# Conditioned block: gated mixer, convolution beside latent attention, then feed-forward network

A Trainium2 kernel in Tile, and a series of changes to it. Each change is traced through the code, then its result is given.

Weights are loaded by `nc.sync` into `st` tiles, and `split` cuts each into a high part on the scalar engine and a low part on the vector engine; `w()` hands these pairs out in the order in which `schedule` and `schedule2` queued them. `mm3` multiplies split operands with three matmuls that accumulate in PSUM, and its `pass_time` advances background generators, such as the 31-tap convolution, between matmuls. `H` holds the current activations as eight 128-row blocks; in `attention` the convolution branch refills blocks 0 to 3 and the heads refill blocks 4 to 7, and `phase_wo` projects all eight through `w_o`. Every phase has its own `p_f` pool, and tiles of one tag share that tag's slots. Dependencies are tracked per tile in code order and turned into semaphores, and a slot passes on only after the last reader of its tile.

## The inputs

The reference program's inputs, by name, type and shape:

~~~text
x: float32 [1, 512, 1024]
c: float32 [1, 1024]
norm_pre_w: float32 [1, 1024]
ada_w: float32 [1, 1024, 3072]
ada_b: float32 [1, 3072]
w_in: float32 [1, 1024, 6144]
pool_w: float32 [1, 4, 256, 256]
pool_scale: float32 [1, 1024]
hgrn_lower_bounds: float32 [1, 1024]
hgrn_norm_w: float32 [1, 128]
w_out: float32 [1, 2048, 1024]
norm_post_w: float32 [1, 1024]
c_2: float32 [1, 1024]
ctx_2: float32 [1, 256, 1024]
c_ctx_2: float32 [1024]
w_ada_2: float32 [1, 1024, 6144]
b_ada_2: float32 [1, 6144]
w_in_2: float32 [1, 1024, 1696]
conv_dw_w_2: float32 [1, 31, 512]
conv_dw_b_2: float32 [1, 512]
conv_ln_g_2: float32 [1, 512]
conv_ln_b_2: float32 [1, 512]
q_norm_g_2: float32 [1, 384]
w_uq_2: float32 [1, 384, 768]
kv_norm_g_2: float32 [1, 256]
w_ukv_2: float32 [1, 256, 1024]
w_o_2: float32 [1, 1024, 1024]
b_o_2: float32 [1, 1024]
ln1_g_2: float32 [1, 1024]
ln1_b_2: float32 [1, 1024]
w_up_2: float32 [1, 1024, 5632]
ffn_dw_w_2: float32 [1, 3, 5632]
ffn_dw_b_2: float32 [1, 5632]
w_down_2: float32 [1, 2816, 1024]
b_down_2: float32 [1, 1024]
ln2_g_2: float32 [1, 1024]
ln2_b_2: float32 [1, 1024]
~~~

## The kernel

This version passes the check below. Parts that the changes do not touch are left out, as marked.

~~~python
import concourse.bass as bass
import concourse.tile as tile
from concourse import mybir
F32 = mybir.dt.float32
F32R = mybir.dt.float32r
U8 = mybir.dt.uint8
AF = mybir.ActivationFunctionType
ALU = mybir.AluOpType
AX = mybir.AxisListType
PSUM = bass.MemoryType.PSUM
S = 512
D = 1024
P = 128
KD = D // P
NT = S // P
HEADS = 8
CTX = 256
NCT = CTX // P
NKT = NCT + NT
QL = 384
KVL = 256
DFF = 2816
NFF = DFF // P
CONVK = 31
PADC = 16
VPW = 15 + S + 15
POOLW = (2, 4, 8, 16)
PADP = 16
EPS = 1e-6
LN_EPS = 1e-5
ALPHA = float(2.0 ** 0.25)
SM_SCALE = float(96.0 ** -0.5)
OUT_ORDER = (4, 5, 6, 0, 1, 2, 3, 7)
LEVELS = (1, 2, 4, 8, 16, 32, 64)
COLS = {}
def _cols(name, n, _at=[0]):
    COLS[name] = (_at[0], n)
    _at[0] += n
    return _at[0]
for _n, _k in (("c", 8), ("c2", 8), ("cc", 8), ("npw", 8), ("ab", 24), ("lbp", 8), ("hnw", 1),
               ("psc", 8), ("b2", 48), ("cw", 4 * CONVK), ("cb", 4), ("clg", 4), ("clb", 4),
               ("qg", 3), ("kg", 2), ("l1g", 8), ("l1b", 8), ("fw", 3 * 2 * NFF), ("fb", 2 * NFF)):
    NCOL = _cols(_n, _k)
ROWS = ("ab_gate", "npost", "b2_g1", "b2_g2", "b_o", "l1g", "l1b", "b_down", "l2g", "l2b")
class Kern:
    def __init__(self, tc, a):
        self.tc, self.nc, self.a = tc, tc.nc, a
        self.items, self.emitted, self.subs, self.taken = [], 0, [], 0
        self.LA = 2
        self.bg, self.turn, self.width = [], 0, 1
        self.spent, self.period = 0.0, 1.3
        self.slots, self.unfinished, self.age = {}, [], 99
    def stage(self, ap):
        n = ap.shape[-1]
        p = self.stages[self.emitted % len(self.stages)]
        st = p.tile([P, 2048], F32, tag="st", bufs=2, name=f"st{self.emitted}")
        self.nc.sync.dma_start(st[:, :n], ap)
        return st
    def add_w(self, ap, sub, where="ring"):
        self.items.append(("w", ap, sub, where))
    def add_fn(self, *fns):
        self.items += [("fn", fn) for fn in fns]
    def emit_next(self):
# ... lines 64 to 74 left out
        for j in range(ap.shape[-1] // sub):
            hi = pool.tile([P, 1024], F32R, tag=tag, bufs=bufs, name=f"wh{i}_{j}")
            lo = pool.tile([P, 1024], F32R, tag=tag, bufs=bufs, name=f"wl{i}_{j}")
            self.split(hi[:, :sub], lo[:, :sub], st[:, j * sub:(j + 1) * sub])
            self.subs.append((hi, lo))
    def ahead(self, n):
        while len(self.subs) < self.taken + n and self.emitted < len(self.items):
            self.emit_next()
    def fns(self):
        while self.emitted < len(self.items) and self.items[self.emitted][0] == "fn":
            self.emit_next()
        self.finish()
    def w(self, la=None):
        self.ahead(1 + (self.LA if la is None else la))
        r = self.subs[self.taken]
        self.subs[self.taken] = None
        self.taken += 1
        return r
    def tick(self):
        if self.bg:
            g = self.bg[self.turn % min(self.width, len(self.bg))]
            self.turn += 1
            if next(g, self) is self:
                self.bg.remove(g)
    def drain(self, n=0):
        while len(self.bg) > n:
            self.tick()
    def pass_time(self, t):
        self.spent += t
        while self.spent >= self.period:
            self.spent -= self.period
            self.tick()
    def mm3(self, out, L, R, first, last):
        mm = self.nc.tensor.matmul
        mm(out, L[0], R[0], start=first, stop=False)
        mm(out, L[0], R[1], start=False, stop=False)
        mm(out, L[1], R[0], start=False, stop=last)
        self.pass_time(out.shape[-1] * (0.65 / 512))
    def ps(self, name):
        return self.p_ps.tile([P, 512], F32, tag="ps", name=name)
    def pz(self, name):
        return self.p_ps.tile([P, 512], F32, tag="z", name=name)
    def small(self, tag, name, n=1):
        return self.p_small.tile([P, n], F32, tag=tag, name=name)
    def col(self, name, i=0, n=1):
        o = COLS[name][0] + i
        return self.cols[:, o:o + n]
    def row(self, t, name, tag=None, bufs=1):
        if tag is not None:
            t = t.tile([P, D], F32, tag=tag, bufs=bufs, name=f"row_{name}")
        i = ROWS.index(name)
        self.nc.sync.dma_start(t, self.a["rows"][i:i + 1, :].to_broadcast([P, D]))
        return t
    def split(self, hi, lo, src):
        self.nc.scalar.activation(hi, src, AF.Copy)
        self.nc.vector.tensor_tensor(lo, src, hi.bitcast(F32), ALU.subtract)
    def rstd(self, out, ssq, scale, eps, n=1):
        self.nc.vector.tensor_scalar(out, ssq, scale, eps, ALU.mult, ALU.add)
        self.nc.gpsimd.tensor_tensor(out, out, self.mhalf[:, :n], ALU.pow)
    def bn(self, name):
        return self.small("bn", f"bn_{name}", 12)
    def ln_scale(self, name, st, n):
        mv = self.small("mv", f"mv_{name}", 2)
        self.nc.vector.bn_aggr(mv, st[:, :6 * n])
        rs = self.small("rs", f"rs_{name}")
        self.rstd(rs, mv[:, 1:2], 1.0, LN_EPS)
        return mv[:, 0:1], rs
    def ln_apply(self, name, dst, src, mean, rs):
        nm = self.small("nm", f"nm_{name}")
        self.nc.vector.tensor_scalar(nm, mean, rs, -1.0, ALU.mult, ALU.mult)
        self.nc.scalar.activation(dst, src, AF.Identity, bias=nm, scale=rs)
    def ln_apply2(self, name, t, mean, rs):
        self.nc.vector.tensor_scalar(t[:, :512], t[:, :512], mean, rs, ALU.subtract, ALU.mult)
        self.ln_apply(name, t[:, 512:], t[:, 512:], mean, rs)
    def stats(self, st, i, src):
        self.nc.vector.bn_stats(st[:, 6 * i:6 * i + 6], src)
    def ada_sum(self, name, ap, cvec):
        nc = self.nc
        st = self.stage(ap).rearrange("p (k n) -> p k n", k=KD)
        acc = [self.p_small.tile([P, 256], F32, tag="acc", bufs=3, name=f"acc_{name}_{ci}") for ci in range(len(cvec))]
# ... lines 155 to 160 left out
    def finish(self, keep=0, age=0):
        u = self.unfinished
        while u and (sum(x[0] for x in u) > keep or u[0][1] <= self.emitted - age):
            u.pop(0)[2]()
# ... lines 165 to 178 left out
    def ada_pair(self, name, ap, use):
        nc = self.nc
        state = {}
        def half(h):
            st = self.stage(ap[h]).rearrange("p (k n) -> p k n", k=4)
            if h == 0:
                state["acc"] = self.p_f.tile([P, 512], F32, tag="accp", bufs=2, name=f"acc_{name}")
            acc = state["acc"]
            for kk in range(4):
                k = 4 * h + kk
                if k == 0:
                    nc.vector.tensor_scalar(acc, st[:, kk, :], self.cs[:, k:k + 1], None, ALU.mult)
                else:
                    nc.vector.scalar_tensor_tensor(acc, st[:, kk, :], self.cs[:, k:k + 1], acc, ALU.mult, ALU.add)
        def end():
            pt = self.ps(f"pc_{name}")
            for j in range(4):
                nc.tensor.matmul(pt[:, j:j + 1], state["acc"][:, j * P:(j + 1) * P], self.ones[:, 0:1], start=True, stop=True)
            use(pt)
# ... lines 198 to 202 left out
            def end():
                pt = self.ps(f"pb_{name}")
                self.nc.tensor.matmul(pt[:, :256], self.ones, acc, start=True, stop=True)
                use(pt[:, :256])
            self.unfinished.append((1, self.emitted, end))
        return fn
    def build(self):
        tc, nc, a = self.tc, self.nc, self.a
        from contextlib import ExitStack
        def pool(name, stack, space=None, bufs=1):
            kw = {} if space is None else {"space": space}
            return stack.enter_context(tc.tile_pool(name=name, bufs=bufs, reuse_waits="tile", **kw))
        with ExitStack() as es:
            self.p_const = pool("const", es)
            self.p_small = pool("small", es, bufs=4)
            self.p_stage = pool("stage", es)
            self.p_ring = pool("ring", es)
            self.p_H = pool("H", es)
            self.slots["ring"] = (self.p_ring, "wr", 6)
            self.constants()
            with ExitStack() as s1:
                self.p_ps = pool("psA", s1, PSUM, 4)
                with ExitStack() as s2:
                    self.p_mix = pool("mix", s2)
                    self.slots["mix"] = (self.p_mix, "mx", 14)
                    self.mix = [None] * 16
                    with ExitStack() as s3:
                        self.p_f = pool("p0", s3)
                        self.stages = [self.p_stage, self.p_f]
                        z6 = self.start()
                    self.stages = [self.p_stage]
                    with ExitStack() as s3:
                        self.p_f = pool("p1", s3)
                        self.mixer(z6)
                    self.p_f = pool("p1o", s2)
                    self.slots["hx"] = (self.p_f, "hx", 4)
                    cn = self.phase_wout()
                s3 = es.enter_context(ExitStack())
                self.p_2 = pool("p2", s3)
                with ExitStack() as s4:
                    self.p_f = pool("p2i", s4)
                    q3 = self.phase2_in(cn)
            with ExitStack() as s1:
                self.p_ps = pool("psB", s1, PSUM, 2)
                self.p_ps2 = pool("psB2", s1, PSUM, 3)
                with ExitStack() as s4:
                    self.p_f = pool("p2a", s4)
                    self.attention(*q3)
            s3.close()
            self.p_ps = pool("psC", es, PSUM, 4)
            with ExitStack() as s4:
                self.p_f = pool("p3", s4)
                self.slots["wx"] = (self.p_f, "wx", 8)
                up = self.phase_wo()
            self.p_f = pool("p4", es)
            self.phase_ffn(up)
    def constants(self):
        nc, a, pc = self.nc, self.a, self.p_const
        self.cols = pc.tile([P, NCOL], F32, name="cols")
        nc.sync.dma_start(self.cols, a["cols"])
        self.ident = pc.tile([P, P], F32, name="ident")
        nc.sync.dma_start(self.ident, a["ident"])
        self.ones = pc.tile([P, P], F32, name="ones")
        nc.vector.memset(self.ones, 1.0)
        self.mhalf = pc.tile([P, 4], F32, name="mhalf")
        nc.vector.memset(self.mhalf, -0.5)
        self.mask = pc.tile([P, len(LEVELS), 256], U8, name="mask")
        self.rc = pc.tile([P, 4, 16], F32, name="rc")
        self.cosn = pc.tile([P, NT, 16], F32, name="cosn")
        self.sinn = pc.tile([P, NT, 16], F32, name="sinn")
        self.krs = pc.tile([P, NKT, 32], F32, name="krs")
        self.H = self.p_H.tile([P, KD, 2, S], F32R, name="H")
        self.g1 = self.p_H.tile([P, D], F32, name="g1")
        self.g2 = self.p_H.tile([P, D], F32, name="g2")
        self.scr = [[nc.dram_tensor(f"scr{i}_{m}", [P, D], F32, kind="Internal").ap() for m in range(NT)] for i in range(2)]
    def late_constants(self):
        nc, a = self.nc, self.a
        st = self.p_stage.tile([P, 2048], F32, tag="st", bufs=2, name="maskf")
# ... lines 281 to 286 left out
    def schedule(self):
        nc, a, pc = self.nc, self.a, self.p_const
        A = self.A = pc.tile([P, 8], F32, name="A")
        B = self.B = pc.tile([P, 8], F32, name="B")
        self.A1 = pc.tile([P, 2, 16], F32, name="A1")
        self.A3 = pc.tile([P, 16], F32, name="A3")
        b1 = pc.tile([P, 8], F32, name="b1")
        b21 = pc.tile([P, 16], F32, name="b21")
# ... lines 295 to 298 left out
        def use_ada1(j):
            def use(pt):
                for i in range(2):
                    k = 2 * j + i
                    nc.scalar.activation(A[:, k:k + 1], pt[:, 2 * i:2 * i + 1], AF.Identity, bias=b1[:, k:k + 1], scale=self.col("npw", k))
                    nc.scalar.activation(B[:, k:k + 1], pt[:, 2 * i + 1:2 * i + 2], AF.Identity, bias=self.col("ab", k))
            return use
        def use_sc1(k):
            def use(ci, sc, sh):
                ts(self.A1[:, ci, k:k + 1], sc, b21[:, k:k + 1], None, ALU.add)
                ts(self.A1[:, ci, 8 + k:9 + k], sh, self.col("b2", k), None, ALU.add)
            return use
# ... lines 311 to 318 left out
        def use_gate(j):
            def use(pt):
                g = self.gw[:, j * 256:(j + 1) * 256]
                nc.vector.tensor_tensor(g, pt, g, ALU.add)
                nc.vector.tensor_tensor(g, g, self.row_np[:, j * 256:(j + 1) * 256], ALU.mult)
            return use
        def use_g(which, j):
            def use(pt):
                g = (self.g1 if which == 1 else self.g2)[:, j * 256:(j + 1) * 256]
                nc.vector.tensor_tensor(g, pt, g, ALU.add)
            return use
# ... lines 330 to 338 left out
        for j in range(4):
            self.add_fn(*ad1[j][0])
            self.add_w(a["w_in0"][j], 768, "mix" if j < 3 else "ring")
        self.add_fn(self.late_constants)
        fill = [f for p in zip(ads1, ads2) for f in p]
        for j in range(3, 24):
            self.add_w(wi[j - 3], 1024)
            if fill:
                self.add_fn(fill.pop(0))
            if j >= 17 and j % 2 == 1:
                self.add_w(a["pool_w"][(j - 17) // 2], 512)
                self.add_fn(adg1[(j - 17) // 2])
        for j in range(8):
            self.add_w(a["w_out"][j], 1024, "ring" if j < 7 else "mix")
            if 1 <= j < 5:
                self.add_fn(adg[j - 1])
        self.add_w(a["w_kv2"][:, :1728], 864, "mix")
        self.add_w(a["w_kv2"][:, 1728:], 576)
        self.add_w(a["w_u2"][0], 1024)
        self.add_w(a["w_u2"][1], 1024)
        self.add_w(a["w_ukv"], 1024)
        for j in range(2):
            self.add_w(a["w_cq2"][j], 768)
        for j in range(2, 4):
            self.add_w(a["w_u2"][j], 1024)
        self.add_w(a["w_uq"][:, 0:1536], 768)
        self.add_w(a["w_uq"][:, 1536:2304], 768)
        self.adg2 = adg2
    def schedule2(self):
        a = self.a
        for j in range(4):
            self.add_w(a["w_o"][j], 1024, "ring" if j < 3 else "wx")
        for j in range(22):
            self.add_w(a["w_up"][j], 1024, "wx" if j < 1 else "ring")
            if 4 <= j < 8:
                self.add_fn(self.adg2[j - 4])
        for n in range(2):
            for j in range(6):
                u = a["w_down"][n * 6 + j]
                self.add_w(u if j < 5 else u[:, :1024], 1024)
    def start(self):
        nc, a, pc, pf, H = self.nc, self.a, self.p_const, self.p_f, self.H
        self.cs = pc.tile([P, 24], F32, name="cs")
        nc.scalar.activation(self.cs, self.col("c", 0, 24), AF.Sigmoid)
        nc.vector.tensor_tensor(self.cs, self.cs, self.col("c", 0, 24), ALU.mult)
        lb = self.lb = pc.tile([P, 8], F32, name="lb")
        oml = self.oml = pc.tile([P, 8], F32, name="oml")
        lt = pc.tile([P, 3, 8], F32, name="lt")
        lp = self.col("lbp", 0, 8)
        nc.vector.tensor_tensor(lt[:, 0, :], lp, lp, ALU.subtract)
        nc.scalar.activation(lt[:, 1, :], lt[:, 0, :], AF.Exp)
# ... lines 390 to 395 left out
        for m in range(NT):
            if m == 3:
                self.emit_next()
            t = pf.tile([P, D], F32, tag="x", bufs=4, name=f"x{m}")
# ... lines 400 to 403 left out
        ssq = pc.tile([P, 8], F32, name="ssq")
        for m in range(NT):
            for j in range(2):
                sq = pf.tile([P, S], F32, tag="sq", name=f"sq{m}_{j}")
# ... lines 408 to 418 left out
        def take_x(n):
            for k in range(len(xT), n):
                t = pf.tile([P, S], F32, tag="xT", bufs=8, name=f"xTs{k}")
                nc.scalar.activation(t, pts[k], AF.Copy)
                xT.append(t)
        for j in range(-1, 4):
            if j < 3:
                take_x(2)
                self.ad1_end[j + 1]()
                for k in (2 * j + 2, 2 * j + 3):
                    hf = pf.tile([P, S], F32, tag="hf", bufs=2, name=f"hf{k}")
# ... lines 430 to 444 left out
    def fi(self, name, n=S):
        return self.p_f.tile([P, PADP + S], F32, tag="fi", bufs=8, name=name)[:, :n]
    def fh(self, name, n=S):
        return self.p_f.tile([P, PADP + S], F32, tag="fh", bufs=8, name=name)[:, :n]
    def kq(self, name):
        return self.p_f.tile([P, S], F32, tag="kq", bufs=4, name=name)
    def ztile(self, name, psum=None):
        w, H = self.w(), self.H
        z = (psum or self.pz)(f"z_{name}")
        for k in range(KD):
            self.mm3(z, [t[:, k * P:(k + 1) * P] for t in w], (H[:, k, 0, :], H[:, k, 1, :]), k == 0, k == KD - 1)
        return z
    def zhalves(self, names):
        H = self.H
        ws = [self.w(0) for _ in names]
        zs = [self.pz(f"z_{n}") for n in names]
        def half(i, m):
            ms = slice(m * 256, (m + 1) * 256)
            for k in range(KD):
                self.mm3(zs[i][:, ms], [t[:, k * P:(k + 1) * P] for t in ws[i]], (H[:, k, 0, ms], H[:, k, 1, ms]), k == 0, k == KD - 1)
        return zs, half
    def take_f(self, h, z):
        f = self.fi(f"f{h}")
        self.nc.scalar.activation(f, z, AF.Sigmoid)
        self.nc.scalar.activation(f, f, AF.Identity, bias=self.lb[:, h:h + 1], scale=self.oml[:, h:h + 1])
        return f
    def take_q(self, h, z):
        q = self.fi(f"q{h}")
        self.nc.scalar.activation(q, z, AF.Copy)
        return q
    def take_g(self, name, z):
        g = self.fi(f"g{name}")
        self.nc.scalar.activation(g, z, AF.Sigmoid)
        self.nc.vector.tensor_tensor(g, z, g, ALU.mult)
        return g
    def put_mix(self, i, src):
        if i in (6, 7):
            hi, lo = self.H[:, i, 0, :], self.H[:, i, 1, :]
        else:
            t = self.p_mix.tile([P, 1024], F32R, tag="mx", bufs=14, name=f"mix{i}")
# ... lines 485 to 560 left out
    def mixer(self, z6):
        nc, pf, H = self.nc, self.p_f, self.H
        V = self.Vm = [pf.tile([P, D], F32, tag="V", bufs=NT, name=f"V{m}") for m in range(NT)]
# ... lines 564 to 574 left out
        def fqg(h):
            f = self.take_f(h, self.ztile(f"f{h}"))
            q = self.take_q(h, self.ztile(f"q{h}"))
            return self.head(h, f, q, self.take_g(f"h{h}", self.ztile(f"g{h}")))
# ... lines 579 to 591 left out
    def pool_branch(self):
        nc, pf = self.nc, self.p_f
        self.row(self.g1, "b2_g1")
        L = PADP + S
        for g in range(4):
# ... lines 597 to 607 left out
            for k in range(2):
# ... lines 609 to 618 left out
                dr = pf.tile([P, 2, S], F32R, tag="dr", name=f"dr{g}_{k}")
# ... lines 620 to 626 left out
    def to_H(self, name, ms, src, A, B, dst=None):
# ... lines 628 to 631 left out
        for b in range(KD // nk):
            pt = self.ps(f"tH_{name}{ms[0]}_{b}")
            hf = self.p_f.tile([P, S], F32, tag="hf", bufs=2, name=f"hf_{name}{ms[0]}_{b}")
# ... lines 635 to 650 left out
        def part(pt, w, s, m):
            for kk in range(2):
                k = 2 * s + kk
                self.mm3(pt, lhs(k, m), [t[:, kk * 512:(kk + 1) * 512] for t in w], k == 0, k == nk - 1)
# ... lines 655 to 672 left out
    def phase_wout(self):
        nc, a, pf, H = self.nc, self.a, self.p_f, self.H
        tt, stt = nc.vector.tensor_tensor, nc.vector.scalar_tensor_tensor
        gw = self.gw = pf.tile([P, D], F32, tag="gw", name="gw")
        self.row(gw, "ab_gate")
        self.row_np = self.row(pf, "npost", "rown")
        hc = [pf.tile([P, 2, 2, CTX], F32R, tag="hx", bufs=4, name=f"hc{k}") for k in range(4)]
        for i in range(NCT):
            t = pf.tile([P, D], F32, tag="cx", bufs=2, name=f"cx{i}")
# ... lines 682 to 687 left out
        ssy = self.p_const.tile([P, 2, NT], F32, name="ssy")
        def half0(left):
            out = []
            for m in range(NT):
                y = pf.tile([P, S], F32, tag="yl", bufs=4, name=f"yl{m}")
# ... lines 693 to 697 left out
        def lhs(k, m):
            return [t[:, m * P:(m + 1) * P] for t in self.mix[korder[k]]]
        ys = []
        def beside(m, i):
            if (m, i) == (3, 2):
                T([0, 1])
        def T(m):
            self.to_H("n", m, [ys[i] for i in m], self.A1[:, 0, 0:8], self.A1[:, 0, 8:16])
        for m, yl, yr in self.proj_N("wo1", lhs, 16, half0, 4, 3, beside):
            xt = pf.tile([P, D], F32, tag="cx", bufs=2, name=f"xr{m}")
            nc.sync.dma_start(xt, a["x"][m * P:(m + 1) * P, :])
            y = pf.tile([P, D], F32, tag="y", bufs=3, name=f"y{m}")
# ... lines 710 to 730 left out
        def latent(m):
            pt = self.pz(f"ckl{m}")
            for k in range(KD):
                self.mm3(pt[:, :288], (H[:, k, 0, m * P:(m + 1) * P], H[:, k, 1, m * P:(m + 1) * P]),
                         [t[:, k % 3 * 288:k % 3 * 288 + 288] for t in wk[k // 3]], k == 0, k == KD - 1)
            cn.append(self.kv_norm("l", m, pt, NCT + m))
# ... lines 737 to 743 left out
    def kv_norm(self, name, i, pt, at):
        nc = self.nc
        ss = self.small("rs", f"ssk{name}{i}")
        t = self.p_f.tile([P, KVL], F32, tag="ck", bufs=4, name=f"cn{name}{i}")
# ... lines 748 to 751 left out
        return t
    def kv_T(self, name, cn, out):
        for k in range(2):
            pT = self.ps(f"ckT{name}{k}")
            for i, t in enumerate(cn):
                self.nc.tensor.transpose(pT[:, i * P:(i + 1) * P], t[:, k * P:(k + 1) * P], self.ident)
            self.nc.scalar.activation(out[k], pT[:, :len(cn) * P], AF.Copy, scale=self.col("kg", k))
    def kv_proj(self, lhs):
        nc, pf = self.nc, self.p_f
        wk, wv = self.w(0), self.w()
        pend = None
        for i in range(NKT):
            pk = self.pz(f"pkk{i}")
            for k in range(2):
                self.mm3(pk, lhs(k, i), [t[:, k * 512:(k + 1) * 512] for t in wk], k == 0, k == 1)
            kn = pf.tile([P, HEADS, 96], F32, tag="kn", bufs=2, name=f"kn{i}")
            nc.scalar.activation(kn[:, :, 0:64], pk.rearrange("p (h d) -> p h d", h=HEADS), AF.Copy)
            nc.gpsimd.tensor_copy(kn[:, :, 64:96], self.krs[:, i:i + 1, :].to_broadcast([P, HEADS, 32]))
            pv = self.pz(f"pv{i}")
            for k in range(2):
                self.mm3(pv, lhs(k, i), [t[:, k * 512:(k + 1) * 512] for t in wv], k == 0, k == 1)
            nc.scalar.activation(self.V[i], pv, AF.Copy)
            if pend is not None:
                self.heads_T(*pend)
            pend = (f"k{i}", kn, self.KT, i)
        return pend
    def heads_T(self, name, src, dst, c):
        nc = self.nc
        for g in range(2):
            pt = self.ps(f"hT_{name}_{g}")
            for h in range(4):
                nc.tensor.transpose(pt[:96, h * P:(h + 1) * P], src[:, 4 * g + h, :], self.ident)
            o = dst[:96, 4 * g:4 * g + 4, c * P:(c + 1) * P]
            nc.scalar.activation(o, pt[:96, :].rearrange("p (h t) -> p h t", h=4), AF.Copy)
    def rope(self, name, v, cos, sin, shape):
        ts = [self.p_f.tile([P] + shape, F32, tag="rp", bufs=4, name=f"rp{name}{i}") for i in range(4)]
        x1, x2 = v[:, :, 0:16], v[:, :, 16:32]
        tt = self.nc.gpsimd.tensor_tensor
        tt(ts[0], x1, cos, ALU.mult)
        tt(ts[1], x2, sin, ALU.mult)
        tt(ts[2], x2, cos, ALU.mult)
        tt(ts[3], x1, sin, ALU.mult)
        tt(x1, ts[0], ts[1], ALU.subtract)
        tt(x2, ts[2], ts[3], ALU.add)
    def gate(self, j, za, zg):
        nc, pf, p2 = self.nc, self.p_f, self.p_2
        vp = p2.tile([P, VPW], F32, tag="vp", bufs=4, name=f"vp{j}")
        nc.vector.memset(vp[:, 0:15], 0.0)
        nc.vector.memset(vp[:, 15 + S:], 0.0)
        sg = pf.tile([P, S], F32, tag="hf", bufs=2, name=f"usg{j}")
        nc.scalar.activation(sg, zg, AF.Sigmoid)
        nc.vector.tensor_tensor(vp[:, 15:15 + S], za, sg, ALU.mult)
        ca = p2.tile([P, S], F32, tag="ca", bufs=4, name=f"ca{j}")
        self.vp.append(vp)
        self.ca.append(ca)
        self.bg.append(self.conv(j, vp, ca))
    def conv(self, j, vp, ca):
        nc = self.nc
        o = j * CONVK
        nc.scalar.activation(ca, vp[:, 0:S], AF.Identity, bias=self.col("cb", j), scale=self.col("cw", o))
        for t in range(1, CONVK):
            nc.vector.scalar_tensor_tensor(ca, vp[:, t:t + S], self.col("cw", o + t), ca, ALU.mult, ALU.add)
            yield
    def conv_rows(self):
        nc = self.nc
        self.yn = []
        for m in range(NT):
            pt = self.ps(f"cvt{m}")
            for j in range(4):
                nc.tensor.transpose(pt[:, j * P:(j + 1) * P], self.ca[j][:, m * P:(m + 1) * P], self.ident)
            yield
            st = self.bn(f"cv{m}")
            self.stats(st, 0, pt)
            t = self.vp[m][:, :S]
            self.ln_apply(f"cv{m}", t, pt, *self.ln_scale(f"cv{m}", st, 1))
            self.yn.append(t)
            yield
    def conv_out(self, j):
        nc, H = self.nc, self.H
        pt = self.ps(f"cvb{j}")
        for m in range(NT):
            nc.tensor.transpose(pt[:, m * P:(m + 1) * P], self.yn[m][:, j * P:(j + 1) * P], self.ident)
        nc.scalar.activation(self.ca[j], pt, AF.Silu, bias=self.col("clb", j), scale=self.col("clg", j))
        self.split(H[:, j, 0, :], H[:, j, 1, :], self.ca[j])
    def phase2_in(self, cn):
        nc, a, pf, H, p2 = self.nc, self.a, self.p_f, self.H, self.p_2
        self.width, self.period, self.spent = 1, 0.85, 0.0
        self.KT = p2.tile([P, HEADS, NKT * P], F32, tag="KT", name="KT")
        self.V = [p2.tile([P, 512], F32, tag="V", bufs=NKT, name=f"Vk{i}") for i in range(NKT)]
        self.QT = p2.tile([P, HEADS, S], F32, tag="QT", name="QT")
        self.ca, self.vp = [], []
        za = self.ztile("ua0")
        self.gate(0, za, self.ztile("ug0"))
        za = self.ztile("ua1")
        ckc = pf.tile([P, 2, 512], F32R, tag="ckc", name="ckc")
        self.split(ckc[:, 0, :], ckc[:, 1, :], self.g2[:, :512])
        ckl = [pf.tile([P, 2, S], F32R, tag="ckl", bufs=2, name=f"cklT{k}") for k in range(2)]
        tf = [pf.tile([P, S], F32, tag="hf", bufs=2, name=f"ckf{k}") for k in range(2)]
        self.kv_T("l", cn, tf)
        for k in range(2):
            self.split(ckl[k][:, 0, :], ckl[k][:, 1, :], tf[k])
        self.rope("k", self.krs[:, NCT:, :], self.cosn, self.sinn, [NT, 16])
        self.gate(1, za, self.ztile("ug1"))
        def lhs(k, i):
            if i < NCT:
                return [ckc[:, s, k * CTX + i * P:k * CTX + (i + 1) * P] for s in range(2)]
            return [ckl[k][:, s, (i - NCT) * P:(i - NCT + 1) * P] for s in range(2)]
        pend = self.kv_proj(lhs)
        pts = [self.pz(f"cq{m}") for m in range(NT)]
        for s in range(4):
            w = self.w()
            for m in range(NT):
                for kk in range(2):
                    k = 2 * s + kk
                    self.mm3(pts[m][:, :QL], (H[:, k, 0, m * P:(m + 1) * P], H[:, k, 1, m * P:(m + 1) * P]),
                             [t[:, kk * QL:(kk + 1) * QL] for t in w], k == 0, k == KD - 1)
            if s == 0:
                self.heads_T(*pend)
        cq = []
        for m in range(NT):
            ss = self.small("rs", f"ssq{m}")
            t = pf.tile([P, QL], F32, tag="cn", bufs=4, name=f"cqn{m}")
            nc.scalar.activation(t, pts[m][:, :QL], AF.Square, accum_out=ss)
            self.rstd(ss, ss, 1.0 / QL, LN_EPS)
            nc.scalar.activation(t, pts[m][:, :QL], AF.Copy, scale=ss)
            cq.append(t)
        za = self.ztile("ua2", self.ps)
        cqT = []
        cq3 = p2.tile([P, 3, 2, P], F32R, name="cq3")
        for k in range(3):
            pT = self.ps(f"cqT{k}")
            for m in range(NT):
                nc.tensor.transpose(pT[:, m * P:(m + 1) * P], cq[m][:, k * P:(k + 1) * P], self.ident)
            tf = pf.tile([P, S], F32, tag="hf", bufs=2, name=f"cqf{k}")
            nc.scalar.activation(tf, pT, AF.Copy, scale=self.col("qg", k))
            t = pf.tile([P, 2, 384], F32R, tag="cqT", bufs=3, name=f"cqTs{k}")
            self.split(t[:, 0, :], t[:, 1, :], tf[:, :384])
            self.split(cq3[:, k, 0, :], cq3[:, k, 1, :], tf[:, 384:])
            cqT.append(t)
        self.gate(2, za, self.ztile("ug2"))
        za = self.ztile("ua3")
        self.gate(3, za, self.ztile("ug3"))
        self.bg.append(self.conv_rows())
        wq = [self.w(0) for _ in range(3)]
        pend = None
        for m in range(NT - 1):
            ms = slice(m * P, (m + 1) * P)
            n = self.queries(m, [(t[:, 0, ms], t[:, 1, ms]) for t in cqT], wq, self.pz, pf)
            if pend is not None:
                self.heads_T(*pend)
            pend = n
        self.heads_T(*pend)
        return [(cq3[:, k, 0, :], cq3[:, k, 1, :]) for k in range(3)], wq
    def queries(self, m, cq, wq, psum, pool):
        qn = pool.tile([P, HEADS, 96], F32, tag="kn", bufs=2 if m < NT - 1 else 1, name=f"qn{m}")
        for g in range(2):
            pq = psum(f"pq{m}_{g}")
            for k in range(3):
                self.mm3(pq[:, :384], cq[k],
                         [t[:, g * 384:(g + 1) * 384] for t in wq[k]], k == 0, k == 2)
            self.nc.scalar.activation(qn[:, 4 * g:4 * g + 4, :], pq[:, :384].rearrange("p (h d) -> p h d", h=4), AF.Copy)
        self.rope(f"q{m}", qn[:, :, 64:96], self.cosn[:, m:m + 1, :].to_broadcast([P, HEADS, 16]),
                  self.sinn[:, m:m + 1, :].to_broadcast([P, HEADS, 16]), [HEADS, 16])
        return f"q{m}", qn, self.QT, m
    def attention(self, *q3):
        nc, a, pf, H = self.nc, self.a, self.p_f, self.H
        self.row(self.g2, "b2_g2")
        self.schedule2()
        def scores(h, i):
            s = self.p_ps2.tile([P, 1024], F32, tag="ps2", name=f"s{h}_{i}")[:, :768]
            q = self.QT[:96, h, i * P:(i + 1) * P]
            nc.tensor.matmul(s[:, 0:512], q, self.KT[:96, h, 0:512], start=True, stop=True)
            nc.tensor.matmul(s[:, 512:768], q, self.KT[:96, h, 512:768], start=True, stop=True)
            sm = self.small("sm", f"sm{h}_{i}", 4)
            nc.vector.tensor_reduce(sm[:, 0:1], s, AX.X, ALU.max)
            nc.vector.tensor_scalar(sm[:, 1:2], sm[:, 0:1], -SM_SCALE, None, ALU.mult)
            p = pf.tile([P, 768], F32, tag="p", bufs=4, name=f"p{h}_{i}")
            nc.scalar.activation(p, s, AF.Exp, bias=sm[:, 1:2], scale=SM_SCALE, accum_out=sm[:, 2:3])
            nc.vector.reciprocal(sm[:, 3:4], sm[:, 2:3])
            nc.vector.tensor_scalar(p, p, sm[:, 3:4], None, ALU.mult)
            return p
        def probs_T(h, i, p, pT):
            t = self.p_ps2.tile([P, 1024], F32, tag="ps2", name=f"t{h}_{i}")[:, :768]
            for c in range(NKT):
                nc.tensor.transpose(t[:, c * P:(c + 1) * P], p[:, c * P:(c + 1) * P], self.ident)
            nc.scalar.activation(pT[:, :, i * P:(i + 1) * P], t.rearrange("p (c q) -> p c q", c=NKT), AF.Copy)
        ot = {}
        def pv(h, pT):
            o = self.ps(f"o{h}")
            for c in range(NKT):
                nc.tensor.matmul(o[:64, :], self.V[c][:, h * 64:(h + 1) * 64], pT[:, c, :], start=c == 0, stop=c == NKT - 1)
            j = h // 2
            if h % 2 == 0:
                ot[j] = pf.tile([P, S], F32, tag="ot", bufs=2, name=f"ot{j}")
            nc.scalar.activation(ot[j][(h % 2) * 64:(h % 2) * 64 + 64, :], o[:64, :], AF.Copy)
            if h % 2 == 1:
                self.split(H[:, 4 + j, 0, :], H[:, 4 + j, 1, :], ot[j])
        todo = [(h, i) for h in range(HEADS) for i in range(NT)]
        ps, pT = {}, {}
        LAG = 2
        for n in range(len(todo) + LAG):
            if n < len(todo):
                ps[n] = scores(*todo[n])
                self.pass_time(1.3)
                if n == 1:
                    last = self.queries(NT - 1, *q3, self.ps, self.p_2)
                if n == 2:
                    self.heads_T(*last)
            m = n - LAG
            if n >= len(todo):
                if n == len(todo):
                    self.drain()
                self.conv_out(2 * (n - len(todo)))
                self.conv_out(2 * (n - len(todo)) + 1)
            if m >= 0:
                h, i = todo[m]
                if i == 0:
                    pT[h] = pf.tile([P, NKT, S], F32, tag="pT", bufs=2, name=f"pT{h}")
                probs_T(h, i, ps.pop(m), pT[h])
                self.pass_time(0.65)
                if i == 0 and h > 0:
                    pv(h - 1, pT[h - 1])
                    self.pass_time(5.2)
        pv(HEADS - 1, pT[HEADS - 1])
    def phase_wo(self):
        nc, a, pf, H = self.nc, self.a, self.p_f, self.H
        tt, stt = nc.vector.tensor_tensor, nc.vector.scalar_tensor_tensor
        gb = self.row(pf, "b_o", "r1")
        tt(gb, gb, self.g1, ALU.mult)
        r1 = []
        for m in range(NT):
            t = pf.tile([P, D], F32, tag="n", bufs=4, name=f"rn{m}")
            nc.sync.dma_start(t, self.scr[0][m])
            stt(t, t, ALPHA, gb, ALU.mult, ALU.add)
            r1.append(t)
        z, st = {}, {}
        def half(m, j, src):
            js = slice(512 * j, 512 * j + 512)
            tt(z[m][:, js], src, self.g1[:, js], ALU.mult)
            tt(z[m][:, js], z[m][:, js], r1[m][:, js], ALU.add)
            self.stats(st[m], j, z[m][:, js])
        def half0(left):
            for m in range(NT):
                z[m] = pf.tile([P, D], F32, tag="z", bufs=4, name=f"z{m}")
                st[m] = self.bn(f"m{m}")
                half(m, 0, left[m])
            return left
        def lhs(k, m):
            k = OUT_ORDER[k]
            return H[:, k, 0, m * P:(m + 1) * P], H[:, k, 1, m * P:(m + 1) * P]
        def beside(m, i):
            if (m, i) == (3, 2):
                T([0, 1])
        def T(m):
            self.to_H("m", m, [z[i] for i in m], self.A3[:, 0:8], self.A3[:, 8:16])
        for m, _, zr in self.proj_N("wo2", lhs, 8, half0, 4, 2, beside):
            half(m, 1, zr)
            self.ln_apply2(f"m{m}", z[m], *self.ln_scale(f"m{m}", st[m], 2))
            nc.scalar.dma_start(self.scr[1][m], z[m])
        T([2])
        zs, part = self.zhalves([f"up{j}_{i}" for j in range(2) for i in range(2)])
        part(0, 0)
        part(1, 0)
        T([3])
        part(2, 0)
        part(3, 0)
        for i in range(4):
            part(i, 1)
        return zs
    def phase_ffn(self, first):
        nc, a, pf = self.nc, self.a, self.p_f
        act = []
        tt, stt = nc.vector.tensor_tensor, nc.vector.scalar_tensor_tensor
        for j in range(NFF):
            y = pf.tile([P, 2, S], F32, tag="t", bufs=4, name=f"fy{j}")
# ... lines 1027 to 1034 left out
            at = pf.tile([P, 2, S], F32R, tag="a", bufs=NFF, name=f"a{j}")
# ... lines 1036 to 1046 left out
        for m in range(NT):
            t = pf.tile([P, D], F32, tag="t", bufs=4, name=f"fz{m}")
# ... lines 1049 to 1053 left out
        def half(m, j, src):
            js = slice(512 * j, 512 * j + 512)
            tt(src, src, self.g2[:, js], ALU.mult)
            tt(z[m][:, js], z[m][:, js], src, ALU.add)
            self.stats(st[m], j, z[m][:, js])
        def half0(left):
            for m in range(NT):
                half(m, 0, left[m])
            return left
        def lhs(k, m):
            return act[k][:, 0, m * P:(m + 1) * P], act[k][:, 1, m * P:(m + 1) * P]
# ... lines 1065 to 1072 left out
def _tiles(w):
    k, m = w.shape
    return w.reshape(k // P, P, m // P, P).transpose(2, 1, 0, 3)
def _pairs(t):
    n, p, k, c = t.shape
    return t.reshape(n // 2, 2, p, k, c).transpose(0, 2, 1, 3, 4).reshape(n // 2, p, 2 * k * c)
def _rows(w, per=4):
    k, n = w.shape
    return w.reshape(k // P // per, per, P, n).transpose(0, 2, 1, 3).reshape(k // P // per, P, per * n)
def _ada(w, order):
    d, n = w.shape
    t = w.reshape(KD, P, n // P, P)[:, :, order, :].transpose(2, 1, 0, 3)
    n = len(order) // 2
    return t.reshape(n, 2, P, KD, P).transpose(0, 2, 3, 1, 4).reshape(n, P, KD * 256)
def _ada_pairs(w, order):
    d, n = w.shape
    t = w.reshape(KD, P, n // P, P)[:, :, order, :].reshape(2, 4, P, len(order) // 4, 512)
    return t.transpose(3, 0, 2, 1, 4).reshape(len(order) // 2, P, 2048)
def pack(i):
# ... lines 1092 to 1111 left out
    o["ada1p"] = _ada_pairs(aw, [x for k in range(8) for x in (8 + k, k)])
    o["ada1"] = _ada(aw, list(range(16, 24)))
    a2 = i["w_ada_2"][0]
    o["ada2"] = _ada(a2, [x for k in range(8) for x in (8 + k, k)] + [x for k in range(8) for x in (32 + k, 24 + k)]
                     + list(range(16, 24)) + list(range(40, 48)))
    w = i["w_in"][0]
    t = _tiles(w)
# ... lines 1119 to 1121 left out
    third = [g(h) for h in range(4, 8) for g in (f, q, gh)]
    last = [x for g in range(4) for x in (u(2 * g), u(2 * g + 1), gp(2 * g), gp(2 * g + 1))]
    v = w[:, 4096:5120]
    o["w_in0"] = t[first].transpose(2, 1, 0, 3).reshape(4, 2, P, 6 * P).transpose(0, 2, 1, 3).reshape(4, P, 12 * P)
    o["w_in"] = cat([_rows(v[:, :512]), _pairs(t[second]), _rows(v[:, 512:]), _pairs(t[third]), _pairs(t[last])])
    o["pool_w"] = i["pool_w"][0].reshape(4, 2, P, 256).transpose(0, 2, 1, 3).reshape(4, P, 512)
    wo = cat([i["w_out"][0][1024:], i["w_out"][0][:1024]])
    o["w_out"] = cat([_rows(wo[:, :512]), _rows(wo[:, 512:])])
    w2 = i["w_in_2"][0]
    t2 = _tiles(w2[:, :1024])
    o["w_u2"] = _pairs(t2[[x for j in range(4) for x in (j, 4 + j)]])
    o["w_cq2"] = _rows(w2[:, 1024:1024 + QL])
    o["w_kv2"] = _rows(w2[:, 1024 + QL:], KD)[0]
    uk = i["w_ukv_2"][0].reshape(KVL, HEADS, 2, 64).transpose(0, 2, 1, 3).reshape(2, P, 2, 512)
    o["w_ukv"] = uk.transpose(1, 2, 0, 3).reshape(P, 2048)
    o["w_uq"] = i["w_uq_2"][0].reshape(3, P, 768).transpose(1, 0, 2).reshape(P, 2304)
    w = i["w_o_2"][0].reshape(KD, P, D)[list(OUT_ORDER)].reshape(D, D)
    o["w_o"] = cat([_rows(w[:, :512]), _rows(w[:, 512:])])
    o["w_up"] = _pairs(_tiles(i["w_up_2"][0])[inter])
    w = i["w_down_2"][0].reshape(NFF, P, 2, 512).transpose(2, 1, 0, 3)
    wd = np.zeros((2, P, 24, 512), w.dtype)
    wd[:, :, :NFF] = w
    o["w_down"] = wd.reshape(2, P, 6, 4, 512).transpose(0, 2, 1, 3, 4).reshape(12, P, 2048)
    o["ident"] = np.eye(P, dtype=np.float32)
    mask = np.zeros((P, len(LEVELS), 64), np.float32)
    for li, cc in enumerate(LEVELS):
        for col in range(64):
            j = col // cc
            mask[2 * cc * j:2 * cc * j + cc, li, col] = 1
    o["mask"] = mask.reshape(P, -1)
    cnt = np.arange(1, 17, dtype=np.float32)
    rc = np.stack([np.float32(1) / np.minimum(cnt, np.float32(wd_)) for wd_ in POOLW])
# ... lines 1154 to 1156 left out
    ang = cat([(tt // 64).astype(np.float32)[:, None] * inv, (tt % 64).astype(np.float32)[:, None] * inv], axis=1)
    o["cosn"] = np.cos(ang).reshape(NT, P, 16).transpose(1, 0, 2)
    o["sinn"] = np.sin(ang).reshape(NT, P, 16).transpose(1, 0, 2)
    return {n: np.ascontiguousarray(v) for n, v in o.items()}
def kernel(**inputs):
# ... lines 1162 to 1166 left out
    args = {n: nc.dram_tensor(f"in_{n}", v.shape, mybir.dt.from_np(v.dtype), kind="ExternalInput").ap() for n, v in arrays.items()}
    args["out"] = nc.dram_tensor("out", [S, D], F32, kind="ExternalOutput").ap()
# ... lines 1169 to 1173 left out
~~~

## The check

Each version is built for the chip and then run in the instruction-level simulator with its race detector on. The run must end, and the outputs must be finite and agree with the reference within bounds. A version can fail by a data race (a PSUM bank conflict among them), a semaphore race, a deadlock, NaN or inf, wrong values, a read of memory that it has not written, or a refusal by the build. The simulator fills memory that was never written with NaN and refuses most reads of bytes that still belong to an earlier tile. Tile gives a tile its slot at its first write; tiles of one tag take their slots in the order in which the code first writes them, while other ready work may be reordered; a deadlock over slots is found when the kernel is built.

## Change 1, to the kernel above

~~~diff
--- before.py
+++ after.py
@@ -997,7 +997,6 @@
                 half(m, 0, left[m])
             return left
         def lhs(k, m):
-            k = OUT_ORDER[k]
             return H[:, k, 0, m * P:(m + 1) * P], H[:, k, 1, m * P:(m + 1) * P]
         def beside(m, i):
             if (m, i) == (3, 2):
@@ -1135,7 +1134,7 @@
     uk = i["w_ukv_2"][0].reshape(KVL, HEADS, 2, 64).transpose(0, 2, 1, 3).reshape(2, P, 2, 512)
     o["w_ukv"] = uk.transpose(1, 2, 0, 3).reshape(P, 2048)
     o["w_uq"] = i["w_uq_2"][0].reshape(3, P, 768).transpose(1, 0, 2).reshape(P, 2304)
-    w = i["w_o_2"][0].reshape(KD, P, D)[list(OUT_ORDER)].reshape(D, D)
+    w = i["w_o_2"][0]
     o["w_o"] = cat([_rows(w[:, :512]), _rows(w[:, 512:])])
     o["w_up"] = _pairs(_tiles(i["w_up_2"][0])[inter])
     w = i["w_down_2"][0].reshape(NFF, P, 2, 512).transpose(2, 1, 0, 3)
~~~

The change removes the `OUT_ORDER` permutation from `lhs` in `phase_wo` and from the packing of `w_o`, so both follow natural block order. Two things are to be checked: whether every block of `H` still meets its own 128 rows of `w_o_2` in both column halves, and whether each matmul of `proj_N` reads its block of `H` only after `conv_out` or `pv` has written it.

`_rows` with `per=4` packs four 128-row blocks of `w` side by side, 512 columns each. Cut at 1024, each column half gives four pairs, and pair s holds blocks 2s and 2s+1. `part` uses one index, `k = 2 * s + kk`, for `lhs(k, m)` and for columns `kk * 512`. Position k used to mean `OUT_ORDER[k]` on both sides and now means k on both sides. The eight products per half are the same; `k == 0` still opens the sum and `k == nk - 1` closes it.

`conv_out` writes blocks 0 and 1 at n = 32, and 2 and 3 at n = 33. `pv` writes blocks 4 to 7, the last one after the loop. All of this stands before `phase_wo`, so each matmul that reads `H` has a tracked dependency on the `split` that filled its block, whichever block comes first. `T` rewrites `H` by token columns while `proj_N` runs, but `m * P:(m + 1) * P` is unchanged, so the columns read after each rewrite stay the same.

Verdict: it passes the check.

Result: the version passed the check.

## Change 2, to the kernel above

~~~diff
--- before.py
+++ after.py
@@ -784,7 +784,7 @@
             o = dst[:96, 4 * g:4 * g + 4, c * P:(c + 1) * P]
             nc.scalar.activation(o, pt[:96, :].rearrange("p (h t) -> p h t", h=4), AF.Copy)
     def rope(self, name, v, cos, sin, shape):
-        ts = [self.p_f.tile([P] + shape, F32, tag="rp", bufs=4, name=f"rp{name}{i}") for i in range(4)]
+        ts = [self.p_2.tile([P] + shape, F32, tag="rp", bufs=4, name=f"rp{name}{i}") for i in range(4)]
         x1, x2 = v[:, :, 0:16], v[:, :, 16:32]
         tt = self.nc.gpsimd.tensor_tensor
         tt(ts[0], x1, cos, ALU.mult)
~~~

The change allocates the four `rp` scratch tiles of `rope` from `p_2`, which spans `phase2_in` and `attention`, instead of from the current `p_f`. Two things are to be checked: whether `p_2` with these tiles fits in SBUF beside the pools open in each phase, and whether each `rope` call gets its four `rp` slots only after the previous call's reads of them.

An `rp` tile is [P, 4, 16] in the call for `"k"` and [P, 8, 16] in the calls for queries. The tag's slot is therefore 512 bytes per partition, and four slots make 2 KiB. `p_2` is open beside `p2i` in `phase2_in`, which calls `rope` for `k` and queries 0 to 2, and beside `p2a` in `attention`, which calls it for query 3. Each of those pools loses the 2 KiB that `p_2` gains, so both sums equal those of the kernel above. `s3.close()` returns `p_2` before `p3` opens.

The five calls now put 20 tiles through the same four slots, query 3 included. In a call the four `ALU.mult` write `ts[0]` to `ts[3]` in order; `ALU.subtract` is the last reader of `ts[0]` and `ts[1]`, and `ALU.add` of `ts[2]` and `ts[3]`. A slot passes on only after that last reader is done. None of a call's six instructions needs anything from a later call, so every slot wait points backwards and no circle can form.

Verdict: it passes the check.

Result: the version passed the check.

## Change 3, to the kernel above

This one passes the check and is taken as given; a later change starts from it.

~~~diff
--- before.py
+++ after.py
@@ -972,6 +972,7 @@
                 if i == 0 and h > 0:
                     pv(h - 1, pT[h - 1])
                     self.pass_time(5.2)
+        self.drain()
         pv(HEADS - 1, pT[HEADS - 1])
     def phase_wo(self):
         nc, a, pf, H = self.nc, self.a, self.p_f, self.H
~~~

## Change 4, on top of change 3

~~~diff
--- before.py
+++ after.py
@@ -241,13 +241,13 @@
                 self.p_2 = pool("p2", s3)
                 with ExitStack() as s4:
                     self.p_f = pool("p2i", s4)
-                    q3 = self.phase2_in(cn)
+                    self.phase2_in(cn)
             with ExitStack() as s1:
                 self.p_ps = pool("psB", s1, PSUM, 2)
                 self.p_ps2 = pool("psB2", s1, PSUM, 3)
                 with ExitStack() as s4:
                     self.p_f = pool("p2a", s4)
-                    self.attention(*q3)
+                    self.attention()
             s3.close()
             self.p_ps = pool("psC", es, PSUM, 4)
             with ExitStack() as s4:
@@ -359,10 +359,10 @@
         self.add_w(a["w_ukv"], 1024)
         for j in range(2):
             self.add_w(a["w_cq2"][j], 768)
-        for j in range(2, 4):
-            self.add_w(a["w_u2"][j], 1024)
+        self.add_w(a["w_u2"][2], 1024)
         self.add_w(a["w_uq"][:, 0:1536], 768)
         self.add_w(a["w_uq"][:, 1536:2304], 768)
+        self.add_w(a["w_u2"][3], 1024)
         self.adg2 = adg2
     def schedule2(self):
         a = self.a
@@ -812,9 +812,9 @@
         for t in range(1, CONVK):
             nc.vector.scalar_tensor_tensor(ca, vp[:, t:t + S], self.col("cw", o + t), ca, ALU.mult, ALU.add)
             yield
-    def conv_rows(self):
-        nc = self.nc
-        self.yn = []
+    def conv_norm(self):
+        nc, H = self.nc, self.H
+        yn = []
         for m in range(NT):
             pt = self.ps(f"cvt{m}")
             for j in range(4):
@@ -824,15 +824,16 @@
             self.stats(st, 0, pt)
             t = self.vp[m][:, :S]
             self.ln_apply(f"cv{m}", t, pt, *self.ln_scale(f"cv{m}", st, 1))
-            self.yn.append(t)
+            yn.append(t)
             yield
-    def conv_out(self, j):
-        nc, H = self.nc, self.H
-        pt = self.ps(f"cvb{j}")
-        for m in range(NT):
-            nc.tensor.transpose(pt[:, m * P:(m + 1) * P], self.yn[m][:, j * P:(j + 1) * P], self.ident)
-        nc.scalar.activation(self.ca[j], pt, AF.Silu, bias=self.col("clb", j), scale=self.col("clg", j))
-        self.split(H[:, j, 0, :], H[:, j, 1, :], self.ca[j])
+        for j in range(4):
+            pt = self.ps(f"cvb{j}")
+            for m in range(NT):
+                nc.tensor.transpose(pt[:, m * P:(m + 1) * P], yn[m][:, j * P:(j + 1) * P], self.ident)
+            yield
+            nc.scalar.activation(self.ca[j], pt, AF.Silu, bias=self.col("clb", j), scale=self.col("clg", j))
+            self.split(H[:, j, 0, :], H[:, j, 1, :], self.ca[j])
+            yield
     def phase2_in(self, cn):
         nc, a, pf, H, p2 = self.nc, self.a, self.p_f, self.H, self.p_2
         self.width, self.period, self.spent = 1, 0.85, 0.0
@@ -875,45 +876,35 @@
             self.rstd(ss, ss, 1.0 / QL, LN_EPS)
             nc.scalar.activation(t, pts[m][:, :QL], AF.Copy, scale=ss)
             cq.append(t)
-        za = self.ztile("ua2", self.ps)
+        za = self.ztile("ua2")
         cqT = []
-        cq3 = p2.tile([P, 3, 2, P], F32R, name="cq3")
         for k in range(3):
             pT = self.ps(f"cqT{k}")
             for m in range(NT):
                 nc.tensor.transpose(pT[:, m * P:(m + 1) * P], cq[m][:, k * P:(k + 1) * P], self.ident)
             tf = pf.tile([P, S], F32, tag="hf", bufs=2, name=f"cqf{k}")
             nc.scalar.activation(tf, pT, AF.Copy, scale=self.col("qg", k))
-            t = pf.tile([P, 2, 384], F32R, tag="cqT", bufs=3, name=f"cqTs{k}")
-            self.split(t[:, 0, :], t[:, 1, :], tf[:, :384])
-            self.split(cq3[:, k, 0, :], cq3[:, k, 1, :], tf[:, 384:])
+            t = pf.tile([P, 2, S], F32R, tag="cqT", bufs=3, name=f"cqTs{k}")
+            self.split(t[:, 0, :], t[:, 1, :], tf)
             cqT.append(t)
         self.gate(2, za, self.ztile("ug2"))
-        za = self.ztile("ua3")
-        self.gate(3, za, self.ztile("ug3"))
-        self.bg.append(self.conv_rows())
         wq = [self.w(0) for _ in range(3)]
         pend = None
-        for m in range(NT - 1):
-            ms = slice(m * P, (m + 1) * P)
-            n = self.queries(m, [(t[:, 0, ms], t[:, 1, ms]) for t in cqT], wq, self.pz, pf)
+        for m in range(NT):
+            qn = pf.tile([P, HEADS, 96], F32, tag="kn", bufs=2, name=f"qn{m}")
+            for g in range(2):
+                pq = self.pz(f"pq{m}_{g}")
+                for k in range(3):
+                    self.mm3(pq[:, :384], (cqT[k][:, 0, m * P:(m + 1) * P], cqT[k][:, 1, m * P:(m + 1) * P]),
+                             [t[:, g * 384:(g + 1) * 384] for t in wq[k]], k == 0, k == 2)
+                nc.scalar.activation(qn[:, 4 * g:4 * g + 4, :], pq[:, :384].rearrange("p (h d) -> p h d", h=4), AF.Copy)
+            self.rope(f"q{m}", qn[:, :, 64:96], self.cosn[:, m:m + 1, :].to_broadcast([P, HEADS, 16]),
+                      self.sinn[:, m:m + 1, :].to_broadcast([P, HEADS, 16]), [HEADS, 16])
             if pend is not None:
                 self.heads_T(*pend)
-            pend = n
+            pend = (f"q{m}", qn, self.QT, m)
         self.heads_T(*pend)
-        return [(cq3[:, k, 0, :], cq3[:, k, 1, :]) for k in range(3)], wq
-    def queries(self, m, cq, wq, psum, pool):
-        qn = pool.tile([P, HEADS, 96], F32, tag="kn", bufs=2 if m < NT - 1 else 1, name=f"qn{m}")
-        for g in range(2):
-            pq = psum(f"pq{m}_{g}")
-            for k in range(3):
-                self.mm3(pq[:, :384], cq[k],
-                         [t[:, g * 384:(g + 1) * 384] for t in wq[k]], k == 0, k == 2)
-            self.nc.scalar.activation(qn[:, 4 * g:4 * g + 4, :], pq[:, :384].rearrange("p (h d) -> p h d", h=4), AF.Copy)
-        self.rope(f"q{m}", qn[:, :, 64:96], self.cosn[:, m:m + 1, :].to_broadcast([P, HEADS, 16]),
-                  self.sinn[:, m:m + 1, :].to_broadcast([P, HEADS, 16]), [HEADS, 16])
-        return f"q{m}", qn, self.QT, m
-    def attention(self, *q3):
+    def attention(self):
         nc, a, pf, H = self.nc, self.a, self.p_f, self.H
         self.row(self.g2, "b2_g2")
         self.schedule2()
@@ -954,15 +945,10 @@
                 ps[n] = scores(*todo[n])
                 self.pass_time(1.3)
                 if n == 1:
-                    last = self.queries(NT - 1, *q3, self.ps, self.p_2)
-                if n == 2:
-                    self.heads_T(*last)
+                    za = self.ztile("ua3", self.ps)
+                    self.gate(3, za, self.ztile("ug3", self.ps))
+                    self.bg.append(self.conv_norm())
             m = n - LAG
-            if n >= len(todo):
-                if n == len(todo):
-                    self.drain()
-                self.conv_out(2 * (n - len(todo)))
-                self.conv_out(2 * (n - len(todo)) + 1)
             if m >= 0:
                 h, i = todo[m]
                 if i == 0:
~~~

The change moves the `ua3`/`ug3` gate into `attention`, computes all queries in `phase2_in`, and turns `conv_rows` and `conv_out` into one background generator, `conv_norm`. Two things are to be checked: whether `w()` hands out the `w_uq` and `w_u2[3]` weights in the order of use with `wr` slots free, and whether `conv_norm` finishes all its `H` blocks using the two `ps` slots it shares.

`schedule` now lists `w_u2[2]` (two pairs), `w_uq` (two pairs, then one) and `w_u2[3]` (two pairs). The code takes `ua2`, `ug2`, three pairs for `wq`, then `ua3` and `ug3` in `attention`, the same sequence. The six `wr` slots hold three pairs. `wq` fills them until its reads for `m = 3`, which stand in `phase2_in`. At `n == 1` the first `w()` queues `ua3`, `ug3` and two pairs of `w_o[0]`: three follow the `wq` pairs and the fourth follows `ua3`, whose matmuls need no later pair.

`ua3` and `ug3` take both `ps` slots, and `gate` reads them before `conv_norm` is appended; until then `bg` holds only `conv`, which uses no PSUM. With `width` 1, `tick` serves `bg[0]` alone, so all four `conv` end before `conv_norm` starts. It keeps one `ps` tile across a `yield`, and `pv` needs one more, freed by its own copy. The `self.drain()` after the loop empties `bg`, so all four blocks are written before `phase_wo`. `ua3` and `ug3` read all of `H` at `n == 1`, before the first `split` in `attention` that refills a block.

Verdict: it passes the check.

Result: the version passed the check.

## Change 5, on top of change 4

~~~diff
--- before.py
+++ after.py
@@ -30,7 +30,6 @@
 LN_EPS = 1e-5
 ALPHA = float(2.0 ** 0.25)
 SM_SCALE = float(96.0 ** -0.5)
-OUT_ORDER = (4, 5, 6, 0, 1, 2, 3, 7)
 LEVELS = (1, 2, 4, 8, 16, 32, 64)
 COLS = {}
 def _cols(name, n, _at=[0]):
@@ -984,7 +983,6 @@
                 half(m, 0, left[m])
             return left
         def lhs(k, m):
-            k = OUT_ORDER[k]
             return H[:, k, 0, m * P:(m + 1) * P], H[:, k, 1, m * P:(m + 1) * P]
         def beside(m, i):
             if (m, i) == (3, 2):
@@ -1122,7 +1120,7 @@
     uk = i["w_ukv_2"][0].reshape(KVL, HEADS, 2, 64).transpose(0, 2, 1, 3).reshape(2, P, 2, 512)
     o["w_ukv"] = uk.transpose(1, 2, 0, 3).reshape(P, 2048)
     o["w_uq"] = i["w_uq_2"][0].reshape(3, P, 768).transpose(1, 0, 2).reshape(P, 2304)
-    w = i["w_o_2"][0].reshape(KD, P, D)[list(OUT_ORDER)].reshape(D, D)
+    w = i["w_o_2"][0]
     o["w_o"] = cat([_rows(w[:, :512]), _rows(w[:, 512:])])
     o["w_up"] = _pairs(_tiles(i["w_up_2"][0])[inter])
     w = i["w_down_2"][0].reshape(NFF, P, 2, 512).transpose(2, 1, 0, 3)
~~~

The change deletes `OUT_ORDER`, so `lhs` in `phase_wo` and the packing of `w_o` both use natural block order. Two things are to be checked: whether block `k` of `H` is multiplied by rows `k*128` onward of `w_o_2` in both column halves, and whether `H` blocks 0 to 3 from `conv_norm` are written before the matmuls of `proj_N` that now begin with them.

Both halves of `o["w_o"]` pass through `_rows` from the same `w`, now in natural order. A unit carries four 128-row blocks, a 1024-column pair carries two, and `part` reads block `k = 2 * s + kk` at columns `kk * 512`. Position k thus holds rows k·128 to k·128+127 in both halves. `lhs` returns `H[:, k, ...]` for the same k: blocks 0 to 3 from the convolution, and block 4+j from heads 2j and 2j+1. The two printed uses of `OUT_ORDER` go with its definition.

`conv_norm` fills block j with `self.split(H[:, j, 0, :], H[:, j, 1, :], self.ca[j])`. `self.drain()` stands after the loop and before the last `pv`; its loop ends only when `bg` is empty, and `next(g, self) is self` removes a generator only after its last statement. All four splits are therefore in the code before `phase_wo`. The matmuls for `k == 0` now start with block 0 and carry a tracked wait on both parts of its split. `conv_norm` takes no weight pair and its PSUM tiles come from `psB`, so it waits on nothing in `phase_wo`.

Verdict: it passes the check.

Result: the version passed the check.

## Change 6, to the kernel above

~~~diff
--- before.py
+++ after.py
@@ -359,10 +359,10 @@
         self.add_w(a["w_ukv"], 1024)
         for j in range(2):
             self.add_w(a["w_cq2"][j], 768)
-        for j in range(2, 4):
-            self.add_w(a["w_u2"][j], 1024)
+        self.add_w(a["w_u2"][2], 1024)
         self.add_w(a["w_uq"][:, 0:1536], 768)
         self.add_w(a["w_uq"][:, 1536:2304], 768)
+        self.add_w(a["w_u2"][3], 1024)
         self.adg2 = adg2
     def schedule2(self):
         a = self.a
~~~

The change queues the two `w_uq` loads ahead of `w_u2[3]` in `schedule`, leaving the code that takes the weights as it was. Two things are to be checked: whether `ztile` for `ua3` and `ug3` and the list `wq` each receive from `w()` the weights meant for them, and whether every column they read of those tiles has been written by `split`.

`w()` returns `self.subs[self.taken]`, strictly in queue order. After the four takes for `cq`, the code takes `ua2`, `ug2`, `ua3`, `ug3`, then three pairs for `wq`. The queue now holds two pairs of `w_u2[2]`, three of `w_uq` and two of `w_u2[3]`. So `ua3` and `ug3` receive the first two `w_uq` pairs, and `wq` receives the third together with both pairs of `w_u2[3]`.

A ring tile is [P, 1024], but `self.split(hi[:, :sub], lo[:, :sub], ...)` with `sub` 768 writes only columns 0 to 767 for `w_uq`. `ztile` reads `t[:, k * P:(k + 1) * P]` for k = 0 to 7. At k = 6 of `ua3`, `mm3` first reads `L[0]`, the high tile, at columns 768 to 895. This tile never wrote them, and in the reused `wr` slot those bytes still belong to an earlier weight, so the read is refused.

The wrong weights in the written columns are a second fault, but values are compared only after the run. On a chip stale bytes would enter the sums as well.

Verdict: it reads memory that it has not written, or goes out of bounds.

Result: the version read memory that it had not written, or went out of bounds.

~~~text
RuntimeError: Attempt to read data for sbuf tensor wh78_0_5122 (id: 638) accessed memory that's potentially conflicting with
  - wh73_1_4575 (line 76, 
~~~
